# A change to a kernel

A Trainium2 kernel in raw Bass. Each change is traced through the code before it is run; then its result is given, and at the end why.

## The inputs

From the reference program:

~~~python
D_MODEL = 1024
BATCH = 1
SEQ = 512
DEPTH = 2
CHUNK = 64
Q_BLOCK = 128
EPS = 1e-6
NEG_INF = -1e30
MLA_HEADS = 8
QK_NOPE = 64
QK_ROPE = 32
V_HEAD = 64
Q_LORA = 256
KV_LORA = 128
ROPE_THETA = 10000.0
MLA_WIDTH = MLA_HEADS * V_HEAD
POOL_WINDOWS = (2, 4, 8, 16)
POOL_GROUPS = 4
POOL_GROUP_DIM = 64
POOL_WIDTH = POOL_GROUPS * POOL_GROUP_DIM
POOL_MAX_WIN = 16
SGU_BLOCK = 128
SGU_GROUPS = 4
SGU_GROUP_DIM = 64
SGU_WIDTH = SGU_GROUPS * SGU_GROUP_DIM
CONV_K = 3
CONV_WIDTH = 256
N_BRANCH = 4
D_FF = ((8 * D_MODEL + 3 * 256 - 1) // (3 * 256)) * 256
IN_SIZES = (Q_LORA, KV_LORA, QK_ROPE, POOL_WIDTH, SGU_WIDTH, SGU_WIDTH,
            CONV_WIDTH, CONV_WIDTH, CONV_WIDTH, N_BRANCH * D_MODEL)
IN_WIDTH = sum(IN_SIZES)
DEPTH_2 = 1
GRID_W = 64
CTX_LEN = 256
NA_HEADS = 8
NA_HEAD_DIM = 64
NA_WIN_ROWS = 8
NA_WIN_COLS = 16
GLA_HEADS = 4
GLA_DK = 64
GLA_DV = 128
GLA_GATE_RANK = 16
GLA_GATE_TAU = 16.0
GLA_LOG_ALPHA_MIN = -1.0
GLA_CHUNK = 64
N_MOD = 6
def setup_inputs(seed=0):
    out = dict(first_inputs(seed))
    for name, value in second_inputs(seed + 1).items():
        if name != "x":
            out[name + "_2"] = value
    return out
def setup_inputs(seed=0):
    import zlib
    import numpy as np
    out = dict(_drawn_inputs(seed))
    spreads = {}
    factors = {'g_cq': 7.263,
     'g_ckv': 4.575,
     'ctx_2': 5.787,
     'c_ctx_2': 3.493,
     'b_mod_2': 6.276,
     'norm1_g_2': 8.0,
     'norm2_g_2': 8.0,
     'na_q_norm_g_2': 8.0,
     'na_k_norm_g_2': 8.0,
     'na_rpb_2': 8.0,
     'gla_w_alpha_2': 6.223,
     'gla_b_alpha_2': 4.224,
     'gla_norm_g_2': 8.0,
     'w_branch_na_2': 2.981}
    for name, (base, spread) in spreads.items():
        noise = np.random.default_rng([zlib.crc32(name.encode()), seed]).standard_normal(out[name].shape)
        drawn = base * np.exp(spread * noise) if base else spread * noise
        out[name] = __import__('jax').numpy.asarray(drawn.astype(out[name].dtype))
    for name, factor in factors.items():
        out[name] = (out[name] * factor).astype(out[name].dtype)
    return out
~~~

## The kernel

This version passes the check below. Parts that the changes do not touch are left out, as marked.

~~~python
import numpy as np
import concourse.bass as bass
from concourse import mybir
from contextlib import ExitStack
F32 = mybir.dt.float32
F32R = mybir.dt.float32r
ALU = mybir.AluOpType
ACT = mybir.ActivationFunctionType
AXX = mybir.AxisListType.X
P, S, D, KT, TT = 128, 512, 1024, 8, 4
DEPTH, HEADS, FT, CTX = 2, 8, 22, 256
EPS = 1e-6
SCALE_MLA = (64 + 32) ** -0.5
# ... lines 14 to 72 left out
S_GLA, S_NAQ, S_NAK, S_BA, S_WA, N_SECOND = 1426, 1427, 1428, 1429, 1433, 1433 + 512
M_SHIFT1, M_GATE1, M_SHIFT2, M_SHIFT1C = (0, 0), (0, 8), (0, 16), (0, 24)
# ... lines 75 to 77 left out
C_IDENT, C_ONES, C_ROPE, C_INV, C_WIN, C_EPS, C_MASKQ, C_MASKK, N_CONST = 0, 128, 256, 768, 800, 802, 803, 931, 1059
class Count:
    def __init__(self, sem):
        self.sem, self.base, self.n, self.outer = sem, 0, 0, []
# ... lines 82 to 93 left out
def build(nc, io):
    NB = io["weights"].shape[0]
    ctx = ExitStack()
    with ctx:
# ... lines 98 to 106 left out
        resid = keep("resid", [P, KT, S])
# ... lines 108 to 148 left out
        early, _ = region(mix_end[0])
# ... lines 150 to 167 left out
        merge, _ = region(mrg_at)
# ... lines 169 to 175 left out
        high, _ = region(rows_pos[0] + 2 * FT * S * 4)
        mod_raw = high("mod_raw", [P, 2, 1024])
        root_row_c = tmp[:, 3, 0:CTX]
# ... lines 179 to 182 left out
        KB = 1024
        second_at = (nc.sbuf_usable_end - N_SECOND * 4) // 64 * 64
        second = at("second", [P, N_SECOND], second_at)
        ctx_raw = at("ctx_raw", [P, KT, CTX], second_at - 8 * KB)
# ... lines 187 to 190 left out
        k_g, q_g, k_gc = lay("k_g", [P, 2, S], 24), lay("q_g", [P, 2, S], 28), lay("k_gc", [P, 2, CTX], 32)
        v_g = lay("v_g", [P, 6, S], 34)
        hc_hi, hc_lo = lay("hc_hi", [P, KT, CTX], 46, F32R), lay("hc_lo", [P, KT, CTX], 54, F32R)
# ... lines 194 to 203 left out
        bias = lay("bias", [P, 4, TT, 256], 40)
# ... lines 205 to 218 left out
        def mod(group, k, n=1):
            return mod_sb[:, group[0], group[1] + k:group[1] + k + n]
        swap = const[:, C_ROPE:C_ROPE + P]
        ident, ones = const[:, C_IDENT:C_IDENT + P], const[:, C_ONES:C_ONES + P]
# ... lines 223 to 230 left out
        bank = [ctx.enter_context(nc.psum_tensor(f"bank{i}", [P, 512], F32)) for i in range(8)]
        def sem(name):
            return ctx.enter_context(nc.semaphore(name))
# ... lines 234 to 256 left out
        mrg_ready, mrg_hi_ready, mrg_lo_ready = (sem(n) for n in ("mrg_ready", "mrg_hi_ready", "mrg_lo_ready"))
        silu_done, f_ready, f_hi_ready, f_lo_ready = (sem(n) for n in ("silu_done", "f_ready", "f_hi_ready", "f_lo_ready"))
        q_rope_done = sem("q_rope_done")
        k_nope_done, dve_step, stored = sem("k_nope_done"), sem("dve_step"), sem("stored")
        cs_loaded, cs_ready, mod_used, mods_done, mod_ready = (sem(n) for n in (
            "cs_loaded", "cs_ready", "mod_used", "mods_done", "mod_ready"))
# ... lines 263 to 270 stand in the diff
                "neg_ready", "exp_ready", "ln_ready", "totals_ready", "decay_ready", "exps_ready", "exp_step",
                "exps_done", "kend_ready", "qk_ready"))
        k_rope_2, q_rope_2, k_root, k_spread, q_root, o_root, o_spread, att_ready, y_t, y_hi_ready, y_lo_ready = (
            sem(n) for n in ("k_rope_2", "q_rope_2", "k_root", "k_spread", "q_root", "o_root", "o_spread", "att_ready",
                             "y_t", "y_hi_ready", "y_lo_ready"))
        bias_loaded = [sem(f"bias_loaded{j}") for j in range(4)]
# ... lines 277 to 294 left out
        def _(sp):
# ... lines 296 to 300 left out
            for k in range(KT):
                sp.dma_start(resid[:, k, :], io["x"][k]).then_inc(x_loaded[k], 16)
            with sp.Fori(0, DEPTH) as l:
# ... lines 304 to 306 left out
                with sp.Fori(0, (BL - B_DOWN) // 4) as i:
                    for j in range(4):
                        load(BL * l + B_DOWN + 4 * i + j, j % 2)
                        n = 24 * l + 4 * i + j
                        sp.wait_ge(mod_used, n + 3)
                        sp.dma_start(mod_raw[:, j % 2, :], mods[n]).then_inc(mod_loaded[j], 16)
            sp.dma_start(swap, io["swap"]).then_inc(swap_loaded, 16)
# ... lines 314 to 319 left out
        def _(pool):
            def split(b, j):
# ... lines 322 to 324 left out
                nc.gpsimd.tensor_tensor(w_lo[:, j, :], w_raw[:, j, :], w_hi[:, j, :].bitcast(F32),
                                        ALU.subtract).then_inc(blocks_split, 1)
# ... lines 327 to 342 left out
        def _(pe):
# ... lines 344 to 369 left out
            def keep_warm(n):
                for _ in range(n):
                    mm(bank[5][:, :], ones, rope, start=True, stop=True)
            def y_norm_spread(n):
                pe.wait_ge(spread_done, n + 1)
                mm(bank[6][:, :], ones, squares[0], start=True, stop=True).then_inc(bc_done, 1)
            def x_norm_sum(n, k):
                pe.wait_ge(x_sq, 8 * n + k + 1 - KT + len(SQUARED_BY_ACT))
                mm(bank[7][:, :], ones, squares[k % 2], start=(k == 0), stop=(k == KT - 1)).then_inc(x_summed, 1)
            def x_norm_sums(n, between=None):
                for k in range(KT):
                    x_norm_sum(n, k)
                    if between is not None:
# ... lines 383 to 388 left out
            def block_product(b, out, slot, rows_hi, rows_lo, ks, start=True, stop=True, norm=None, each=None):
                pe.wait_ge(hi_split, b + 1)
                for t, k in enumerate(ks):
                    high_parts(out, slot, t, rows_hi[:, k, :], rows_lo[:, k, :], start and t == 0)
                    if each is not None:
                        each(k)
                if norm is not None:
# ... lines 396 to 414 left out
            def half_full(b, out, slot, half):
                if half == 0:
# ... lines 417 to 428 left out
            def first_two(b, outs, lo0, slot, signal=True, norm=None):
# ... lines 430 to 432 left out
                for k in range(KT):
# ... lines 434 to 437 left out
                    if norm is not None:
# ... lines 439 to 442 left out
            def ffn(b0, lo0, ordinal, down_ordinal, f0, odd=0, norm=None, post_norm=None, ahead=None,
                    within=None):
# ... lines 445 to 454 left out
                for i in range(2):
                    for m in range(4):
                        if ahead is not None:
                            ahead(4 * i + m)
                        free(m, down_ordinal(m) + i)
                        for part in range(3):
                            pe.wait_ge(f_lo_ready, f0 + 2 + (16 if part < 2 else FT))
# ... lines 462 to 468 stand in the diff
                    for pr in range(2):
                        b0 = b_bra + 6 * i + 3 * pr
                        for j in range(2):
                            free(j, which("bra", j, 2 * i + pr, l))
                            full(b_bra + 6 * i + 3 * pr + j, bank[j][:, :], (3 * pr + j + odd) % 2)
# ... lines 474 to 481 left out
            def w_out(l, b_out, which, at, odd=0, norm=None):
                _, _, _, _, m_hi, m_lo, _ = at
# ... lines 484 to 499 left out
            def mod_sums(j0, n):
                for j in range(j0, j0 + n):
                    last = mm(bank[5][:, j:j + 1], mod_acc[:, j, :], ones[:, 0:1], start=True, stop=True)
                return last
            def context_sums(t):
                if t in (2, 4):
                    pe.wait_ge(ctx_squared, t // 2)
                    for j in range(4):
                        last = mm(bank[6][:, 0:CTX], ones, ctx_sq[:, j, :], start=(t == 2 and j == 0),
                                  stop=(t == 4 and j == 3))
                    last.then_inc(ctx_ss, 1)
            def first_mods(k):
                if k == 0:
                    pe.wait_ge(mod_used, 24 * (DEPTH - 1) + 16 + 4)
                if k < 16:
# ... lines 515 to 520 stand in the diff
                    last = product(out[:, 0:CTX], slot, k, hc_hi[:, k, :], hc_lo[:, k, :], k == 0, k == KT - 1)
                return last
            pe.wait_ge(const_loaded, 16)
            mm(bank[7][:, :], ones, rope, start=True, stop=True)
            for k in range(KT):
                if k in SQUARED_BY_ACT:
# ... lines 527 to 529 left out
                mm(bank[7][:, :], ones, tmp[:, k % 4, :], start=(k == 0), stop=(k == KT - 1)).then_inc(x_summed, 1)
# ... lines 531 to 534 left out
            for l in range(DEPTH):
# ... lines 536 to 540 left out
                def k_r(half):
                    block_product(BL * l + B_KR[half], kr_out[:, :], B_KR[half] % 2, raw_hi, raw_lo,
                                  range(4 * half, 4 * half + 4), half == 0, half == 1)
                for u, b in ((4, B_PIN[0]), (5, B_PIN[1]), (6, B_SU), (7, B_SU + 1)):
# ... lines 545 to 559 left out
                    if u == 5:
                        for tt in range(TT):
                            for k in range(2):
                                mm(bank[7][:, tt:tt + 1], tmp[:, k, tt * P:tt * P + P], ones[:, 0:1],
                                   start=(k == 0), stop=(k == 1))
                        for tt in range(TT):
                            last = mm(bank[7][:, 4 + tt:5 + tt], tmp[:, 2, tt * P:tt * P + P], ones[:, 0:1],
                                      start=True, stop=True)
                        last.then_inc(cq_ss, 1)
                for half in range(2):
                    slot = (B_SV + half) % 2
                    pe.wait_ge(hi_split, BL * l + B_SV + half + 1)
                    for tt in range(TT):
                        out = early_bank(8 + tt) if half == 0 else bank[tt]
                        tok = slice(tt * P, tt * P + P)
                        for t in range(4):
                            k, cols = 4 * half + t, slice(t * 256, t * 256 + 256)
                            mm(out[:, 0:256], act_hi[:, k, tok], w_hi[:, slot, cols], start=(k == 0), stop=False)
                            mm(out[:, 0:256], act_lo[:, k, tok], w_hi[:, slot, cols], start=False, stop=False)
                    take(BL * l + B_SV + half)
                    for tt in range(TT):
                        tok = slice(tt * P, tt * P + P)
                        for t in range(4):
                            k, cols = 4 * half + t, slice(t * 256, t * 256 + 256)
# ... lines 584 to 683 left out
                merging(l, BL * l + B_BRA, use, merge_1)
                w_out(l, BL * l + B_OUT, use, merge_1, norm=2 * l)
                y_norm_last(2 * l)
                keep_warm(2)
                y_norm_spread(2 * l)
# ... lines 689 to 695 stand in the diff
                    mod_sums(0, 7)
                    y_norm_spread(2 * l + 1)
                    mod_sums(7, 15)
                    b = BL * (l + 1) + B_CQ
                    outs = [bank[0][:, :], bank[1][:, :]]
# ... lines 701 to 703 left out
                    for k in range(KT):
# ... lines 705 to 710 left out
                        mod_sums(22 + k, 1)
                    mod_sums(30, 2).then_inc(mods_done, 1)
                else:
                    y_norm_last(2 * l + 1)
                    take(B2)
                    out = take_bank("lr_c")
                    context(out, 0, range(4))
                    y_norm_spread(2 * l + 1)
                    part(context(out, 0, range(4, KT)))
                    take(B2 + 1)
# ... lines 721 to 726 stand in the diff
                for t in range(2):
                    c = 2 * j + t
# ... lines 729 to 736 stand in the diff
                for k in range(KT):
                    product(out[:, :], slot, k, act_hi[:, k, :], act_lo[:, k, :], k == 0, k == KT - 1)
                context(take_bank(name_c), slot, range(KT)).then_inc(blocks_done, 1)
            def latents(rel, name):
                full(B2 + rel, take_bank(name)[:, :], (B2 + rel) % 2)
            def values(rel, name):
                for part_ in range(4):
                    take(B2 + rel + part_)
                    for tt in range(6):
                        out = take_bank(f"{name}{tt}") if part_ == 0 else bank[BANK_OF[f"{name}{tt}"]]
                        for t in range(2):
# ... lines 748 to 750 left out
                            else:
                                rows_hi, rows_lo = (r[:, k, (tt - TT) * P:(tt - TT) * P + P] for r in (hc_hi, hc_lo))
# ... lines 753 to 763 left out
            pe.wait_ge(swap_loaded, 16)
# ... lines 765 to 785 left out
            def values_turned(m):
# ... lines 787 to 789 left out
                for half in range(2):
                    mm(out[64 * half:64 * half + 64, 0:P], rows_m[:, 448 * half:448 * half + 64], ident,
# ... lines 792 to 814 left out
            def gla_sums(p):
                for s in range(2):
                    read_out(pe, f"o{2 * p + s}")
                    for tt in range(TT):
                        j = 4 * (2 * p + s) + tt
                        last = mm(bank[BANK_OF["oss"]][:, j:j + 1], tmp[:, 2 * p + s, tt * P:tt * P + P],
                                  ones[:, 0:1], start=True, stop=True)
# ... lines 822 to 1057 left out
        def _(act):
# ... lines 1059 to 1061 left out
            def rows_out(n, b0, per, then=None):
                run(root[:, 4:5], ones[:, 0:1], ACT.Sqrt)
                for t in range(KT):
# ... lines 1065 to 1068 left out
                    if t == KT - 1:
                        act.wait_ge(y_sum, 8 * n + 8 + 2)
                        run(root[:, 0:4], bank[7][:, 0:4], ACT.Sqrt, bias=eps, scale=1.0 / D).then_inc(root_done, 1)
                    run(y[:, t, :], bank[m][:, :], ACT.Copy).then_inc(bank_free[m], 1)
                    if then is not None:
                        then(t)
            def context_norm(t):
                if t in (0, 2):
# ... lines 1077 to 1080 left out
                    run(ctx_sq[:, :, :], ctx_raw[:, 2 * t:2 * t + 4, :], ACT.Square).then_inc(ctx_squared, 1)
                if t == 4:
                    act.wait_ge(f_lo_ready, FT * DEPTH + 2)
                    act.wait_ge(ctx_ss, 2)
                    run(root_row_c, bank[6][:, 0:CTX], ACT.Sqrt, bias=eps, scale=1.0 / D).then_inc(ctx_root, 1)
# ... lines 1086 to 1093 stand in the diff
                    act.wait_ge(x_summed, 8 * n + k + 1)
                    run(squares[k % 2], resid[:, k, :], ACT.Square).then_inc(x_sq, 1)
            def x_norm(n):
                act.wait_ge(x_summed, 8 * n + 8 + 2)
                run(root_row, bank[7][:, :], ACT.Sqrt, bias=eps, scale=1.0 / D).then_inc(x_root, 1)
            def apply_hi(l):
                for k in range(KT):
                    act.wait_ge(t_ready, 8 * l + k + 1)
                    run(act_hi[:, k, :], bank[NORM_BANK[k % 3]][:, :], ACT.Copy).then_inc(hi_ready, 1)
            def ffn(b0, ordinal, f0):
                with act.Fori(0, FT // 2) as i:
                    for j in range(2):
# ... lines 1106 to 1108 left out
                        run(f_hi[:, 2 * i + j, :], tmp[:, 2 + j, :], ACT.Copy).then_inc(f_hi_ready, 1)
            def ffn_scaled(b0, ordinal, f0):
                with act.Fori(0, FT // 2) as i:
                    for j in range(2):
# ... lines 1113 to 1115 left out
                        run(f_hi[:, 2 * i + j, :], tmp[:, 2 + j, :], ACT.Copy).then_inc(f_hi_ready, 1)
            def merging(l, b_bra, which, at):
                at_hi, _, gates, _, m_hi, _, _ = at
                with act.Fori(0, 2) as i:
                    for pr in range(2):
# ... lines 1121 to 1125 left out
                        for j in range(2):
                            m = 4 * i + 2 * pr + j
                            act.wait_ge(mrg_ready, 8 * l + m + 1)
                            run(m_hi[:, m, :], bank[2 + j][:, :], ACT.Copy).then_inc(mrg_hi_ready, 1)
            def out_of(name, dst, func=ACT.Copy, cols=S, part=slice(0, P), at_col=0, **kw):
# ... lines 1131 to 1135 left out
            run(root[:, 5:6], ones[:, 0:1], ACT.Silu)
            def raw_high(l, k):
                run(raw_hi[:, k, :], resid[:, k, :], ACT.Copy, scale=g_pre[:, k:k + 1]).then_inc(raw_hi_ready, 1)
            act.wait_ge(g_pre_loaded, 16)
            for k in range(KT):
                act.wait_ge(x_ready, k + 1)
                if k in SQUARED_BY_ACT:
                    if k >= 4:
                        act.wait_ge(x_summed, k - 4 + 1 + 2)
                    run(tmp[:, k % 4, :], resid[:, k, :], ACT.Square).then_inc(x_sq, 1)
                if k < 4:
                    raw_high(0, k)
                elif k > 4:
                    run(bank[k - 3][:, :], resid[:, k - 1, :], ACT.Copy, scale=g_pre[:, k - 1:k]).then_inc(x_in_bank, 1)
                    act.wait_ge(x_in_bank, k - 4)
                    run(raw_hi[:, k - 1, :], bank[k - 3][:, :], ACT.Copy).then_inc(raw_hi_ready, 1)
            run(bank[5][:, :], resid[:, KT - 1, :], ACT.Copy, scale=g_pre[:, KT - 1:KT]).then_inc(x_in_bank, 1)
            act.wait_ge(x_in_bank, 4)
            run(raw_hi[:, KT - 1, :], bank[5][:, :], ACT.Copy).then_inc(raw_hi_ready, 1)
            act.wait_ge(cs_loaded, 16)
            run(cs[:, :, :], cs[:, :, :], ACT.Silu).then_inc(cs_ready, 1)
            run(root[:, 5:6], ones[:, 0:1], ACT.Sqrt)
            for l in range(DEPTH):
# ... lines 1159 to 1162 left out
                run(bank[6][:, :], rstd_row, ACT.Copy).then_inc(x_bc, 1)
# ... lines 1164 to 1167 left out
                for u in (5,):
                    act.wait_ge(blocks_done, BL * l + B_PIN[u - 4] + 1)
                    run(pin[:, u - 4, 16:], bank[EARLY_BANK[u]][:, :], ACT.Copy).then_inc(bank_free[EARLY_BANK[u]], 1)
                act.wait_ge(cq_ss, l + 1)
                run(root_c[:, 0:4], bank[7][:, 0:4], ACT.Sqrt, bias=eps, scale=1.0 / 256)
                run(root_c[:, 4:8], bank[7][:, 4:8], ACT.Sqrt, bias=eps, scale=1.0 / 128).then_inc(cq_root, 1)
                for u in (6, 7):
                    act.wait_ge(blocks_done, BL * l + B_SU + u - 5)
                    run(s_u[:, u - 6, :], bank[EARLY_BANK[u]][:, :], ACT.Copy).then_inc(bank_free[EARLY_BANK[u]], 1)
                act.wait_ge(blocks_done, BL * l + B_SV + 2)
                for tt in range(TT):
                    run(cv_b[:, tt // 2, tt % 2 * 256:tt % 2 * 256 + 256], bank[tt][:, 0:256], ACT.Square, accum_out=ss_v[:, tt:tt + 1])
                    run(s_v[:, tt, :], bank[tt][:, 0:256], ACT.Copy).then_inc(bank_free[tt], 1)
                for u in range(8, 12):
                    evacuated(u, l)
                run(root_v[:, :], ss_v[:, :], ACT.Sqrt, bias=eps, scale=1.0 / 256).then_inc(sv_root, 1)
                for j in range(3):
                    act.wait_ge(cqn_t, 3 * l + j + 1)
                    run(br_hi[:, j, :], cq_raw[:, j, :], ACT.Copy).then_inc(cqn_hi, 1)
                for u in (12, 13):
                    act.wait_ge(blocks_done, BL * l + B_CVC + u - 11)
                    run(cv_c[:, u % 2, :], bank[EARLY_BANK[u]][:, :], ACT.Copy).then_inc(bank_free[EARLY_BANK[u]], 1)
                act.wait_ge(blocks_done, BL * l + B_UQN + 1)
                for m in range(4):
                    u = 16 + m
                    run(q_nope[:, m, :], bank[EARLY_BANK[u]][:, :], ACT.Copy).then_inc(bank_free[EARLY_BANK[u]], 1)
                for u in (20, 21):
                    act.wait_ge(blocks_done, BL * l + B_CVB + u - 19)
                    run(cv_b[:, u % 2, :], bank[EARLY_BANK[u]][:, :], ACT.Copy).then_inc(bank_free[EARLY_BANK[u]], 1)
                for j in range(2):
                    act.wait_ge(conv_ready, 2 * l + j + 1)
                    run(br_hi[:, 4 + j, :], bank[6 + j][:, :], ACT.Copy).then_inc(br_hi_ready, 1)
                for m in range(4):
                    u = K_NOPE_USE[m]
                    act.wait_ge(k_nope_done, 4 * l + m + 1)
                    run(k_nope[:, m, :], bank[EARLY_BANK[u]][:, :], ACT.Copy).then_inc(bank_free[EARLY_BANK[u]], 1)
# ... lines 1204 to 1212 left out
                for c in range(2):
                    act.wait_ge(sgu_ready, 2 * l + c + 1)
                    run(br_hi[:, 2 + c, :], bank[EARLY_BANK[36 + c]][:, :], ACT.Copy).then_inc(br_hi_ready, 1)
                with act.Fori(0, HEADS // 2) as i:
                    for s in range(2):
# ... lines 1218 to 1227 left out
                        for qt in range(TT):
                            keys, at_p = (qt + 1) * P, qt * (qt + 1) // 2 * P
                            act.wait_ge(negmax_ready, 4 * h + qt + 1)
                            run(prob[:, at_p:at_p + keys], bank[4 + qt][:, 0:keys], ACT.Exp,
                                bias=negmax[:, qt:qt + 1], scale=SCALE_MLA,
# ... lines 1233 to 1236 left out
                        for kt, at_t in ((1, 512), (2, 896)):
                            act.wait_ge(prob_turned, 4 * h + kt + 1)
                            run(prob_t[:, s, at_t:at_t + (TT - kt) * P], bank[4 + kt][:, 0:(TT - kt) * P],
                                ACT.Copy).then_inc(prob_t_ready, 1)
                    act.wait_ge(pv_done, 4 * l + i + 1)
                    run(oa_hi[:, i, :], bank[3][:, :], ACT.Copy).then_inc(oa_hi_ready, 1)
                merging(l, BL * l + B_BRA, use, merge_1)
                rows_out(2 * l, BL * l + B_OUT, 1)
                for k in range(KT):
                    act.wait_ge(x_ready, 16 * l + 8 + k + 1)
                    run(act_hi[:, k, :], resid[:, k, :], ACT.Copy, scale=col(G_PRE_FFN, k)).then_inc(hi_ready, 1)
                    act.wait_ge(x_summed, 8 * (2 * l + 1) + k + 1)
                    run(squares[k % 2], resid[:, k, :], ACT.Square).then_inc(x_sq, 1)
                x_norm(2 * l + 1)
                if l == DEPTH - 1:
                    act.dma_start(ctx_raw[:, :, :], io["ctx"]).then_inc(ctx_loaded, 16)
# ... lines 1253 to 1256 left out
                if l < DEPTH - 1:
                    act.wait_ge(g_pre_loaded, 16 * (l + 1) + 16)
                    for k in range(KT):
# ... lines 1260 to 1262 left out
                        run(squares[k % 2], resid[:, k, :], ACT.Square).then_inc(x_sq, 1)
# ... lines 1264 to 1274 left out
            for j in range(2):
                ready(act, f"zc{j}")
                run(la[:, 2 * j, S:S + CTX], bank[BANK_OF[f"zc{j}"]][:, 0:CTX], ACT.Identity, bias=sec(S_BA + 2 * j))
                out_of(f"zc{j}", la[:, 2 * j + 1, S:S + CTX], ACT.Identity, cols=CTX, at_col=CTX,
                       bias=sec(S_BA + 2 * j + 1))
            def apply_hi_mod(n, shift):
                for k in range(KT):
                    act.wait_ge(t_ready, 8 * (DEPTH + n) + k + 1)
                    run(act_hi[:, k, :], tmp[:, k % 4, :], ACT.Identity, bias=mod(shift, k)).then_inc(hi_ready, 1)
# ... lines 1284 to 1297 left out
            run(la[:, :, :], la[:, :, :], ACT.Ln, bias=ones[:, 0:1]).then_inc(ln_ready, 1)
# ... lines 1299 to 1302 left out
            for m in range(4):
# ... lines 1304 to 1310 left out
                run(grid(k_na[:, m, 0:S]), raster, ACT.Copy, scale=sec(S_NAK)).then_inc(bank_free[BANK_OF[f"kn{m}"]], 1)
# ... lines 1312 to 1315 left out
            def values_turned(m):
                ready(act, f"vtc{m}")
                run(v_na[:, 0:4, m * P:m * P + P], bank[BANK_OF[f"vt{m}"]][:, :].rearrange("p (t d) -> p t d", t=4),
                    ACT.Copy).then_inc(bank_free[BANK_OF[f"vt{m}"]], 1)
                run(v_na[:, 4:6, m * P:m * P + P],
                    bank[BANK_OF[f"vtc{m}"]][:, 0:CTX].rearrange("p (t d) -> p t d", t=2),
                    ACT.Copy).then_inc(bank_free[BANK_OF[f"vtc{m}"]], 1)
            for m in range(4):
# ... lines 1324 to 1326 left out
                run(grid(v_feat[:, m % 2, 0:S]), bank[BANK_OF[f"vn{m}"]][:, :].rearrange("p (r g c) -> p r g c", r=8, g=8),
                    ACT.Copy).then_inc(bank_free[BANK_OF[f"vn{m}"]], 1)
# ... lines 1329 to 1366 left out
            for m in range(4):
# ... lines 1368 to 1370 left out
                run(grid(q_na[:, m, :]), raster, ACT.Copy, scale=sec(S_NAQ)).then_inc(bank_free[BANK_OF[f"qn{m}"]], 1)
# ... lines 1372 to 1388 left out
            def y_high(h):
                read_out(act, f"ob{h}")
                run(y_hi[:, h, :], o_gla[:, h, :], ACT.Copy).then_inc(y_hi_ready, 1)
# ... lines 1392 to 1435 left out
            for k in range(KT):
                act.wait_ge(bank_free[k % 4], use_2("down", k % 4, k // 4, 0) + 2)
                act.dma_start(io["out"][k], resid[:, k, :]).then_inc(stored, 16)
            act.wait_ge(stored, 16 * KT)
        @block.vector
        def _(dve):
# ... lines 1442 to 1447 left out
            def y_squares(n, each=None):
                for t in range(KT):
# ... lines 1450 to 1456 left out
                    else:
                        dve.wait_ge(y_sum, 8 * n + t + 2)
                        v.tensor_tensor(sum_sq, sum_sq, squares[t % 2], ALU.add).then_inc(y_sum, 1)
# ... lines 1460 to 1472 left out
            def apply(l):
                def low(k):
                    dve.wait_ge(hi_ready, 16 * l + k + 1)
                    v.tensor_tensor(act_lo[:, k, :], bank[NORM_BANK[k % 3]][:, :], act_hi[:, k, :].bitcast(F32),
                                    ALU.subtract).then_inc(lo_ready, 1)
# ... lines 1478 to 1490 left out
            def raw_low(l, k):
                dve.wait_ge(raw_hi_ready, 8 * l + k + 1)
                v.scalar_tensor_tensor(raw_lo[:, k, :], resid[:, k, :], g_pre[:, k:k + 1], raw_hi[:, k, :].bitcast(F32),
                                       ALU.mult, ALU.subtract).then_inc(raw_lo_ready, 1)
            def add_rows(gains, x0, then=None):
# ... lines 1496 to 1502 left out
                for k in range(KT):
                    following = scaled(k + 1) if k < KT - 1 and then is None else None
                    dve.wait_ge(step.sem, there)
                    v.tensor_tensor(resid[:, k, :], resid[:, k, :], tmp[:, k % 4, :], ALU.add).then_inc(x_ready, 1)
# ... lines 1507 to 1510 left out
            def ffn_scaled(rstd_there, b0, ordinal, f0):
                with dve.Fori(0, FT // 2) as i:
                    for j in range(2):
# ... lines 1514 to 1525 left out
                        v.tensor_tensor(f_lo[:, 2 * i + j, :], tmp[:, 2 + j, :], f_hi[:, 2 * i + j, :].bitcast(F32),
                                        ALU.subtract).then_inc(f_lo_ready, 1)
            def ffn(b0, ordinal, f0):
                with dve.Fori(0, FT // 2) as i:
                    for j in range(2):
# ... lines 1531 to 1536 left out
                        v.tensor_tensor(f_lo[:, 2 * i + j, :], tmp[:, 2 + j, :], f_hi[:, 2 * i + j, :].bitcast(F32),
                                        ALU.subtract).then_inc(f_lo_ready, 1)
            def merging(l, b_bra, which, at):
                at_hi, at_lo, gates, sums, m_hi, m_lo, _ = at
                with dve.Fori(0, 2) as i:
                    step.enter(i, 4)
                    for pr in range(2):
                        b0 = b_bra + 6 * i + 3 * pr
                        for j in range(2):
# ... lines 1546 to 1554 left out
                            v.tensor_tensor(out, sums[:, m, :], out, ALU.add).then_inc(mrg_ready, 1)
                        for j in range(2):
                            m = 4 * i + 2 * pr + j
                            dve.wait_ge(mrg_hi_ready, 8 * l + m + 1)
                            v.tensor_tensor(m_lo[:, m, :], bank[2 + j][:, :], m_hi[:, m, :].bitcast(F32),
                                            ALU.subtract).then_inc(bank_free[2 + j], 1)
# ... lines 1561 to 1563 left out
            def modulation(l, us):
                for u in us:
                    n, j, chunk = 24 * l + u, u % 4, u // 4
                    half, g = chunk // 3, chunk % 3
                    dve.wait_ge(mod_loaded[j], 96 * l + 16 * (u // 4) + 16)
                    for k in (2 * j, 2 * j + 1):
                        raw = mod_raw[:, j % 2, k % 2 * 512:k % 2 * 512 + 512]
                        for who in ((1, 0) if g == 0 else (0,)):
                            sums, to = bank[4 + who][:, :], (8 * g if who == 0 else 24) + 4 * half
# ... lines 1573 to 1578 left out
                            else:
                                ins = v.scalar_tensor_tensor(sums, raw, cs[:, who, k:k + 1], bank[4 + who][:, :],
                                                             ALU.mult, ALU.add)
# ... lines 1582 to 1584 left out
                    v.memset(credit[:, 8:9], 0.0).then_inc(mod_used, 1)
            def context_scaled():
                dve.wait_ge(second_loaded, 16)
                dve.wait_ge(mods_first, 1)
                for at in (0, 24):
                    v.tensor_copy(mod_sb[:, 1, at:at + 8], bank[5][:, at:at + 8]).then_inc(mod_copied, 1)
                dve.wait_ge(mod_copied, 2)
                v.tensor_tensor(mod_sb[:, 0, :], mod_sb[:, 0, :], sec(S_BM, 32), ALU.add)
                for at in (0, 24):
                    last = v.tensor_tensor(mod_sb[:, 1, at:at + 8], mod_sb[:, 1, at:at + 8], sec(S_BM + 32 + at, 8), ALU.add)
                did(last)
                v.scalar_tensor_tensor(gain1[:, :], mod(M_SCALE1, 0, 8), 1.0, sec(S_N1, 8), ALU.add, ALU.mult)
                v.scalar_tensor_tensor(gain1_c[:, :], mod(M_SCALE1C, 0, 8), 1.0, sec(S_N1, 8), ALU.add, ALU.mult)\
                    .then_inc(mod_ready, 1)
                dve.wait_ge(mod_ready, DEPTH)
                dve.wait_ge(ctx_rstd, 1)
                for k in range(KT):
                    v.scalar_tensor_tensor(ctx_raw[:, k, :], ctx_raw[:, k, :], gain1_c[:, k:k + 1],
                                           bank[6][:, CTX:2 * CTX], ALU.mult, ALU.mult).then_inc(ctx_t, 1)
            def context_low():
                for k in range(KT):
# ... lines 1606 to 1613 stand in the diff
                v.memset(credit[:, b:b + 1], 0.0).then_inc(bank_free[b], 1)
            v.memset(mx[:, :], 0.0).then_inc(acc_ready, 1)
            for j in range(4):
                v.memset(credit[:, 28 + j:29 + j], 0.0).then_inc(mod_used, 1)
            for j in range(2):
# ... lines 1619 to 1623 left out
            for k in range(KT):
                dve.wait_ge(x_loaded[k], 16)
                v.memset(credit[:, 20 + k:21 + k], 0.0).then_inc(x_ready, 1)
                if k not in SQUARED_BY_ACT:
                    if k >= 4:
                        dve.wait_ge(x_summed, k - 4 + 1 + 2)
                    v.tensor_tensor(tmp[:, k % 4, :], resid[:, k, :], resid[:, k, :], ALU.mult).then_inc(x_sq_odd, 1)
# ... lines 1631 to 1635 left out
            for k in range(4, KT):
                dve.wait_ge(raw_hi_ready, k + 1)
                v.tensor_tensor(raw_lo[:, k, :], bank[k - 2][:, :], raw_hi[:, k, :].bitcast(F32), ALU.subtract)\
                    .then_inc(raw_lo_ready, 1)
            for l in range(DEPTH):
# ... lines 1641 to 1644 left out
                if l > 0:
                    dve.wait_ge(mods_done, l)
# ... lines 1647 to 1665 left out
                for s in range(2):
                    last = v.tensor_tensor(k_st[64:96, s, :], rope_scr[0:32, 0, :], rope_scr[0:32, 1, :], ALU.add)
# ... lines 1668 to 1679 left out
                did(v.tensor_tensor(s2[:, :, 1:], pin[:, :, 1:], pin[:, :, :-1], ALU.add))
                did(v.tensor_tensor(s4[:, :, 3:], s2[:, :, 3:], s2[:, :, 1:-2], ALU.add))
                did(v.tensor_tensor(s2[:, 1, 7:], s4[:, 1, 7:], s4[:, 1, 3:-4], ALU.add))
                did(v.tensor_tensor(s4[:, 1, 15:], s2[:, 1, 15:], s2[:, 1, 7:-8], ALU.add))
                for half, win in ((slice(0, 64), s2), (slice(64, 128), s4)):
                    for c in range(2):
                        did(v.scalar_tensor_tensor(pooled[half, c, :], win[half, c, 16:],
                                                   const[half, C_WIN + c:C_WIN + c + 1], pin[half, c, 16:],
                                                   ALU.mult, ALU.subtract))
                    did(v.tensor_tensor(win[half, :, 16:32], win[half, :, 16:32], inv16[half], ALU.mult))
                    last = v.tensor_tensor(pooled[half, :, 0:16], win[half, :, 16:32], pin[half, :, 16:32],
                                           ALU.subtract)
                    if half.start == 0:
# ... lines 1693 to 1698 left out
                for j in range(3):
                    dve.wait_ge(cqn_hi, 3 * l + j + 1)
                    v.tensor_tensor(br_lo[:, j, :], cq_raw[:, j, :], br_hi[:, j, :].bitcast(F32), ALU.subtract)\
# ... lines 1702 to 1735 left out
                def stage_qk(i, heads=(0, 1)):
                    for s in heads:
                        half = slice(64 * s, 64 * s + 64)
                        v.tensor_copy(q_st[64:96, s, :], q_rope[32 * s:32 * s + 32, i, :])
                        v.tensor_copy(q_st[0:64, s, :], q_nope[half, i, :])
                        v.tensor_copy(k_st[0:64, s, :], k_nope[half, i, :]).then_inc(staged, 1)
# ... lines 1742 to 1746 left out
                for j in range(2):
                    dve.wait_ge(br_hi_ready, 6 * l + 1 + j)
                    v.tensor_tensor(br_lo[:, 4 + j, :], bank[6 + j][:, :], br_hi[:, 4 + j, :].bitcast(F32),
                                    ALU.subtract).then_inc(br_lo_ready, 1)
                stage_qk(0, (1,))
                for c in range(2):
                    dve.wait_ge(br_hi_ready, 6 * l + 3 + c)
                    b = EARLY_BANK[34 + c]
                    v.scalar_tensor_tensor(br_lo[:, c, :], bank[b][:, :], col(POOL_SCALE, c), br_hi[:, c, :].bitcast(F32),
                                           ALU.mult, ALU.subtract).then_inc(br_lo_ready, 1)
# ... lines 1757 to 1765 left out
                for c in range(2):
                    dve.wait_ge(br_hi_ready, 6 * l + 5 + c)
                    b = EARLY_BANK[36 + c]
                    v.tensor_tensor(br_lo[:, 2 + c, :], bank[b][:, :], br_hi[:, 2 + c, :].bitcast(F32),
                                    ALU.subtract).then_inc(br_lo_ready, 1)
# ... lines 1771 to 1833 left out
                def rows_low(k):
                    dve.wait_ge(hi_ready, 8 * (2 * l + 1) + k + 1)
                    v.scalar_tensor_tensor(act_lo[:, k, :], resid[:, k, :], col(G_PRE_FFN, k),
                                           act_hi[:, k, :].bitcast(F32), ALU.mult, ALU.subtract).then_inc(lo_ready, 1)
# ... lines 1838 to 1841 left out
                def beside(t):
                    if l < DEPTH - 1 or t < KT - 1:
                        modulation(l, range(3 * t, 3 * t + 3))
                    if l == DEPTH - 1 and t == 5:
                        dve.wait_ge(ctx_root, 1)
                        v.reciprocal(bank[6][:, CTX:2 * CTX], root_row_c).then_inc(ctx_rstd, 1)
# ... lines 1848 to 1866 left out
            def apply_mod(a, gain, shift):
                def low(k):
                    if a == 2 * DEPTH and k == 0:
                        dve.wait_ge(mods_done, DEPTH)
                    dve.wait_ge(hi_ready, 8 * a + k + 1)
                    v.scalar_tensor_tensor(act_lo[:, k, :], tmp[:, k % 4, :], mod(shift, k),
                                           act_hi[:, k, :].bitcast(F32), ALU.add, ALU.subtract).then_inc(lo_ready, 1)
# ... lines 1874 to 1887 left out
            def rope_2(name, name_s, dst, signal):
# ... lines 1889 to 1894 left out
                for m in range(2):
                    read_out(dve, f"{name_s}{m}")
                    v.tensor_tensor(dst[:, m, :], dst[:, m, :], tmp[:, 2 + m, :], ALU.add).then_inc(signal, 1)
# ... lines 1898 to 1956 left out
            for p in range(2):
                if p == 1:
                    ready(dve, "o1")
                for d in range(2):
# ... lines 1961 to 1966 left out
                    for n in order:
                        half = n % 2
# ... lines 1969 to 2056 left out
            def na_low(p):
                dve.wait_ge(na_o_hi, p + 1)
                v.tensor_tensor(tile_order(o_lo[:, p, 0:S]), bank[3][:, :].rearrange("p (g r c) -> p g r c", g=8, r=8),
                                tile_order(o_hi[:, p, :]).bitcast(F32), ALU.subtract).then_inc(bank_free[3], 1)
# ... lines 2061 to 2084 left out
            def add_gated(b0, per, group, stage):
                for m in range(KT):
                    dve.wait_ge(blocks_done, b0 + per * (m + 1))
                    v.scalar_tensor_tensor(resid[:, m, :], bank[m % 4][:, :], mod(group, m), resid[:, m, :],
                                           ALU.mult, ALU.add).then_inc(bank_free[m % 4], 1)
# ... lines 2090 to 2164 left out
    for half, pos in ((0, t // 64), (1, t % 64)):
# ... lines 2166 to 2252 left out
~~~

## The check

Each version is built for the chip and then run in the instruction-level simulator with its race detector on. The run must end, and the outputs must be finite and agree with the reference within bounds. A version can fail by a data race, a semaphore race, a deadlock, NaN or inf, wrong values, a read of memory that it has not written, or a refusal by the build. The simulator fills memory that was never written with NaN and refuses most reads of bytes that still belong to an earlier tile.

## Change 1, to the kernel above

~~~diff
--- before.py
+++ after.py
@@ -263,8 +263,8 @@
         mod_loaded = [sem(f"mod_loaded{j}") for j in range(4)]
         g_pre_loaded, ident_placed = sem("g_pre_loaded"), sem("ident_placed")
         ctx_loaded, second_loaded, part_done = sem("ctx_loaded"), sem("second_loaded"), sem("part_done")
-        swap_loaded, mods_first, mod_copied, ctx_rstd = (
-            sem(n) for n in ("swap_loaded", "mods_first", "mod_copied", "ctx_rstd"))
+        swap_loaded, mods_first, mod_copied, ctx_rstd, ctx_shifted = (
+            sem(n) for n in ("swap_loaded", "mods_first", "mod_copied", "ctx_rstd", "ctx_shifted"))
         ctx_squared, ctx_ss, ctx_root, ctx_t, ctx_hi, ctx_lo = (sem(n) for n in ("ctx_squared", "ctx_ss", "ctx_root", "ctx_t", "ctx_hi", "ctx_lo"))
         neg_ready, exp_ready, ln_ready, totals_ready, decay_ready, exps_ready, exp_step, exps_done, kend_ready, \
             qk_ready = (sem(n) for n in (
@@ -462,7 +462,7 @@
                             block_product(b0 + 2 * FT + 12 * i + 3 * m + part, bank[m][:, :], (3 * m + part + odd) % 2,
                                           f_hi, f_lo, range(8 * part, min(8 * part + 8, FT)), part == 0, part == 2,
                                           post_norm if i == 1 and m == 3 and part == 2 else None,
-                                          within if i == 1 and m == 2 else None)
+                                          within[m - 2] if within is not None and i == 1 and m >= 2 else None)
             def merging(l, b_bra, which, at, odd=0):
                 at_hi, at_lo, _, _, _, _, heads_from = at
                 with pe.Fori(0, 2) as i:
@@ -515,6 +515,12 @@
                     last = mod_sums(k if k < 8 else 16 + k, 1)
                 if k == 15:
                     last.then_inc(mods_first, 1)
+            def second_mods(k):
+                if k == 0:
+                    pe.wait_ge(mod_copied, 2)
+                    pe.wait_ge(mod_used, 24 * (DEPTH - 1) + 20 + 4)
+                if k < 8:
+                    mod_sums(8 + k, 1)
             def context(out, slot, ks):
                 for k in ks:
                     pe.wait_ge(ctx_lo, k + 1)
@@ -689,7 +695,7 @@
                 keep_warm(3)
                 ffn(BL * l + B_FFN, 16 * l + 8, lambda b: use("ffn", b, 0, l), lambda b: use("down", b, 0, l), FT * l,
                     norm=2 * l + 1, post_norm=2 * l + 1, ahead=context_sums if l == DEPTH - 1 else None,
-                    within=first_mods if l == DEPTH - 1 else None)
+                    within=(first_mods, second_mods) if l == DEPTH - 1 else None)
                 if l < DEPTH - 1:
                     pe.wait_ge(mod_used, 24 * l + 24 + 4)
                     y_norm_last(2 * l + 1)
@@ -721,6 +727,7 @@
                     part(context(take_bank("kgc0"), 1, range(KT)))
                     pe.wait_ge(mod_used, 24 * DEPTH + 4)
                     x_norm_sums(2 * l + 2)
+            mod_sums(16, 8).then_inc(mods_done, 1)
             read_out(pe, "lr_c")
             for j in range(2):
                 out = take_bank(f"zc{j}")
@@ -729,8 +736,8 @@
                     last = mm(out[:, t * CTX:t * CTX + CTX], second[0:32, S_WA + c * P:S_WA + c * P + P],
                               z_lr[0:32, S:S + CTX], start=True, stop=True)
                 part(last)
-            mod_sums(8, 16).then_inc(mods_done, 1)
-            mm(bank[6][:, :], ones, resid[:, 0, :], start=True, stop=True)
+            for _ in range(3):
+                mm(bank[6][:, :], ones, resid[:, 0, :], start=True, stop=True)
             def both(rel, name, name_c, slot):
                 take(B2 + rel)
                 out = take_bank(name)
@@ -1086,8 +1093,13 @@
                 if t == 6:
                     act.wait_ge(blocks_done, BL * (DEPTH - 1) + B_DOWN + 3 * 7 + 1)
                     for k in range(KT):
-                        act.wait_ge(ctx_t, k + 1)
-                        run(hc_hi[:, k, :], ctx_raw[:, k, :], ACT.Identity, bias=mod(M_SHIFT1C, k)).then_inc(ctx_hi, 1)
+                        act.wait_ge(ctx_t, KT)
+                        if k >= 2:
+                            act.wait_ge(ctx_lo, k - 1)
+                        half = bank[6][:, k % 2 * CTX:k % 2 * CTX + CTX]
+                        run(half, ctx_raw[:, k, :], ACT.Identity, bias=mod(M_SHIFT1C, k)).then_inc(ctx_shifted, 1)
+                        act.wait_ge(ctx_shifted, k + 1)
+                        run(hc_hi[:, k, :], half, ACT.Copy).then_inc(ctx_hi, 1)
             def x_squares(n, updated):
                 for k in range(KT):
                     updated(k)
@@ -1606,8 +1618,8 @@
                     if k == 6:
                         dve.wait_ge(blocks_done, BL * (DEPTH - 1) + B_DOWN + 3 * 7 + 2)
                     dve.wait_ge(ctx_hi, k + 1)
-                    v.scalar_tensor_tensor(hc_lo[:, k, :], ctx_raw[:, k, :], mod(M_SHIFT1C, k),
-                                           hc_hi[:, k, :].bitcast(F32), ALU.add, ALU.subtract).then_inc(ctx_lo, 1)
+                    v.tensor_tensor(hc_lo[:, k, :], bank[6][:, k % 2 * CTX:k % 2 * CTX + CTX],
+                                    hc_hi[:, k, :].bitcast(F32), ALU.subtract).then_inc(ctx_lo, 1)
             did(v.memset(pick[:, :], 0.0))
             did(v.memset(pick[:, 3:4], 1.0))
             for b in range(8):
~~~

### Trace

1. The diff, hunk by hunk.
 - One new semaphore, `ctx_shifted`.
 - `ffn` takes `within` as a pair: `within[0]` for i=1, m=2 and `within[1]` for m=3.
 - A new PE helper `second_mods` waits `mod_copied` 2 and `mod_used` 24*(DEPTH-1)+24, then writes bank[5] columns 8..15.
 - The call site passes `(first_mods, second_mods)`.
 - `mod_sums(16, 8).then_inc(mods_done, 1)` moves ahead of `read_out(pe, "lr_c")`. The old `mod_sums(8, 16)` goes, and the filler matmul into bank[6] now runs three times.
 - In ACT `context_norm(6)`, the shifted context goes to `bank[6][:, k % 2 * CTX:...]` and is then copied to `hc_hi`.
 - In DVE `context_low`, the same half of bank[6] minus `hc_hi` gives `hc_lo`.

2. Semaphore creation: the tuple has five names and five targets. `ctx_shifted` is incremented only by the ACT shift and waited only at k+1, so its values 1..8 match its waits 1..8.

3. `within` indexing. For l=0 `within` is None, and `within is not None` guards it. For l=1, i=1, m=2 picks index 0 and m=3 picks index 1. `each(k)` runs k=0..7 in part 0, 8..15 in part 1 and 16..21 in part 2. `second_mods` acts for k=0..7 only, giving columns 8..15, one each.

4. Are columns 8..15 final by then? In `modulation`, `chunk = u // 4`, `g = chunk % 3` and `to = 8*g + 4*half`. Columns 8..15 belong to g=1, which is chunks 1 and 4, so the last u is 19. There are four initial credits in `mod_used`, so the value after u=19 is 24*(DEPTH-1)+20+4, which is what the wait asks. Columns 16..23 come from chunk 5, u=20..23, and the moved `mod_sums(16, 8)` stands after `pe.wait_ge(mod_used, 24 * DEPTH + 4)`.

5. Can the new PE wait close a cycle? PE stops inside down block 3*7, part 0. It needs u=19, which falls in `beside(6)` (u = 18, 19, 20), and it needs `mod_copied` 2. Row block 6 is already finished on PE, so ACT can evacuate it before `context_norm(6)` waits for block 3*7+1. DVE `context_scaled` copies after `mods_first` (PE, m=2, k=15) and before waiting `ctx_rstd`. The weight load for u=20 sits beside block B_DOWN+20, earlier than block 21. Only `context_low` needs block 21 or 22. The call sites of `context_scaled` and `context_low` are left out. With the modulation first and `context_low` last, nothing waits in a circle.

6. Bank[5] between engines. DVE copies columns 0..7 and 24..31 of bank[5]. PE then writes columns 8..15 of that same bank, but only after `pe.wait_ge(mod_copied, 2)`. DVE's last use of bank[5] as the `who == 1` accumulator is chunk 3, u=12..15, which precedes u=19. These accesses are ordered. Whether a later `take_bank` name maps to bank 5 before `mods_done` depends on the unprinted `BANK_OF`.

7. Three fillers into bank[6] use the same operands on the same queue. They repeat an overwrite at the place where one stood, and each has start and stop. No new engine gets between them.

8. ACT shift, operands: SBUF fp32 in, PSUM fp32 out with a bias column, then PSUM in and SBUF F32R out. Both are legal for ScalarE. DVE has one PSUM input and one SBUF input, within the limit of one PSUM tensor. The read after write on ACT is held by `act.wait_ge(ctx_shifted, k + 1)`.

9. Does the shift destroy `rstd` in bank[6] columns CTX:2*CTX? `context_scaled` reads it for all eight k and increments `ctx_t` each time. ACT now waits `ctx_t` KT before its first write, so those reads are over. Columns 0:CTX held the sums read by ACT for `root_row_c`; `ctx_root`, `ctx_rstd` and `ctx_t` chain after that.

10. Reuse of a half. At k=2 ACT waits `ctx_lo` 1, so low 0 has read half 0. At k=5 it waits 4, so low 3 has read half 1. At k=7 it waits 6, so low 5 has read half 1. Byte for byte, the double buffering is right.

11. Are the two halves separate for the hardware? bank[6] is `[P, 512]` F32, 2 KiB per partition, exactly one bank. Each half is 256 columns of that bank, over all four quadrants. The Trainium skill's PSUM page says that ScalarE and VectorE in the same bank and quadrant at once raise a collision, disjoint columns included, and that guarding must be by bank and quadrant rather than by address.
 Take the first trips.
 - k=0: ACT writes half 0, copies it to `hc_hi[0]` and increments `ctx_hi` to 1.
 - DVE passes `dve.wait_ge(ctx_hi, 1)` and reads bank[6] half 0.
 - k=1: ACT waits only `ctx_t` 8, already met, and writes bank[6] half 1.
 Nothing makes ACT's k=1 write wait for DVE's low 0, because the `ctx_lo` wait begins at `k >= 2`. Likewise nothing makes DVE's low 0 wait for ACT's k=1 write.
 - k=4: ACT waits `ctx_lo` 3, so low 2 is finished, while low 3 may be reading half 1 as ACT writes half 0.
 The overlap is the intended steady state and recurs on every trip: ACT's next shift and copy against DVE's current subtraction.

12. Does an unseen line hold DVE back? At k=0 DVE has only its `ctx_hi` wait, since the extra `blocks_done` wait is at `k == 6`. Before the change `context_low` read SBUF only, so this pairing on bank[6] is new.

13. Next bank[6] writer: `y_norm_spread(2 * l + 1)` on PE writes the whole bank after only `context(out, 0, range(4))`, which means `ctx_lo` 4. It also waits `spread_done`. `root_done` on ACT comes at t=7, after all of `context_norm(6)`. The k=6 wait for block 3*7+2 makes sense only if `context_low` precedes the last row's squares, so the spread would follow it on DVE. The exact line is left out; this is a secondary risk.

14. Weighing. Counts, values and deadlock freedom look right. What stands open is ACT writing one half of bank[6] while DVE reads the other with no order between them, from k=0/1 onwards. It is met before the spread question of step 13. Values in the simulator would likely be correct, so the failure expected is a reported PSUM bank conflict. The remaining doubt is whether the detector works by bank or only by address.

Verdict before the run: it fails with a data race (chance of passing: 36 in 100).

### Result

The version failed with a data race.

~~~text
PsumBankConflict: PSUM bank conflict (core 0): DVE READ(bank6) and the earlier Activation WRITE(bank6) both use PSUM bank 6, partitions 0-31, and nothing orders them: the earlier instruction is Activation instruction #530 and engine DVE is only synchronized with Activation instructions through #529.
Prior Instruction I-9591 : ACT Activation wait:S[ctx_t]>=8 out=[dt.float32@bank6_set+256:[[512, 128], [1, 256]]] in=[dt.float32@ctx_raw_127_set+256:[[2048, 128], [1, 256]], dt.float32@mod_sb_75_set+25:[[64, 128], [1, 1]], 1, 0] func=ActivationFunctionType.Identity  update:S[ctx_shifted]++1
Current Instruction I-12424 : DVE TensorTensor wait:S[ctx_hi]>=1 out=[dt.float32r@hc_lo_135_set:[[2048, 128], [1, 256]]] in=[dt.float32@bank6_set:[[512, 128], [1, 256]], dt.float32@hc_hi_134_set:[[2048, 128], [1, 256]]] op=AluOpType.subtract  update:S[ctx_lo]++1
~~~

## Trying a fix

Step 11 found this fault: `DVE READ(bank6)` at `S[ctx_hi]>=1` is low 0 on half 0; `Activation instruction #530`, writing `bank6_set+256`, is shift 1. The repair must order them by bank: shift k waits for `ctx_lo` k, from k=1, covering every later pair too.

~~~diff
--- before.py
+++ after.py
@@ -1095,6 +1095,6 @@
                     for k in range(KT):
                         act.wait_ge(ctx_t, KT)
-                        if k >= 2:
-                            act.wait_ge(ctx_lo, k - 1)
+                        if k >= 1:
+                            act.wait_ge(ctx_lo, k)
                         half = bank[6][:, k % 2 * CTX:k % 2 * CTX + CTX]
                         run(half, ctx_raw[:, k, :], ACT.Identity, bias=mod(M_SHIFT1C, k)).then_inc(ctx_shifted, 1)
~~~

Shift k and copy k now follow low k-1, and low k follows copy k, so the engines alternate on bank 6. The new risk is a cycle at k=7: ACT waits for low 6, which waits for two parts of down row 7. The printed PE lines need nothing later from ACT for those. Left-out bank assignments could still expose bank 5, and the spread into bank 6 likely follows low 7, so moderate doubt remains. Chance of passing: 77 in 100.

The patched version passed the check.

The run confirms the cause and that the wait at k=7 closes no cycle in the check; it was not run on a chip. The patch cures the fault: bank 6 now alternates strictly between the engines. It gives up the overlap of ACT's next shift and copy with DVE's subtraction, so the two halves no longer serve as a double buffer. The forecast's doubts about bank assignments and the spread rested on left-out lines.

## Why change 1 failed

Two engines in one PSUM bank and 32-partition quadrant must be ordered, whatever the columns: that is the rule of the Trainium skill's PSUM page and of the message. The `ctx_lo` waits guarded bytes, not the bank. Before the change both engines formed the shifted context from `ctx_raw` in SBUF, each adding the shift itself, so no PSUM bank was shared here.

The page measured the rule for ScalarE and VectorE on trn2, disjoint columns included: `PSUM_COLLISION` and status 1004. Colliding reads mostly return wrong data; a write that collides only with a read landed intact. So on a chip DVE's read could return wrong values whenever the two overlap; this kernel was not run on one.

The trace in hindsight. The forecast was right, and step 11 decided it.

Two side remarks are false. Step 4 says that columns 16..23 come from chunk 5; with `to = 8*g + 4*half`, columns 16..19 come from chunk 2 (u=8..11) and only 20..23 from chunk 5. Both are final by the wait for `24 * DEPTH + 4`, so its conclusion stands. Step 5 says "Only `context_low` needs block 21 or 22"; ACT's `context_norm(6)` waits for `B_DOWN + 3 * 7 + 1`, which is block 21 finished. The cycle argument survives.

Steps 5, 6 and 13 rested on left-out call sites, `BANK_OF` and the row order. The patched version keeps the `second_mods` and `mod_sums` moves and still reads bank 6 in `context_low`, and the spread into bank 6 is unchanged. It passed, so the check found no fault in any of these, step 13's risk included.

To carry over. When two engines work in separate parts of one PSUM bank, as when a ScalarE to VectorE hand-over is moved from SBUF into its two halves, check that every access of one engine is ordered with the other engine's accesses anywhere in that bank and quadrant, not only with those in the same half.
